# A change to a kernel

A Trainium2 kernel in Tile. Each change is traced through the code before it is run; then its result is given, and at the end why.

## The inputs

From the reference program:

~~~python
D_MODEL = 1024
BATCH = 1
SEQ = 512
DEPTH = 2
CHUNK = 64
N_EVEN = (DEPTH + 1) // 2
N_ODD = DEPTH // 2
EPS = 1e-6
POOL_WINDOWS = (2, 4, 8, 16)
POOL_GROUP = D_MODEL // 8
POOL_WIDTH = POOL_GROUP * len(POOL_WINDOWS)
SC_WIDTH = D_MODEL // 2
SC_GROUPS = 8
CONV_WIDTH = 3
AB_IN = POOL_WIDTH + 3 * SC_WIDTH
AB_OUT = POOL_WIDTH + SC_WIDTH
GLA_HEADS = 4
GLA_DK = D_MODEL // 2
GLA_DV = D_MODEL
GLA_HK = GLA_DK // GLA_HEADS
GLA_HV = GLA_DV // GLA_HEADS
GLA_RANK = 16
GLA_TAU = 16.0
GLA_IN = 2 * GLA_DK + 2 * GLA_DV + GLA_RANK
D_FF = 2816
kernel_name = "hybrid_pool_shortconv_gla_convffn"
_drawn_inputs = setup_inputs
def setup_inputs(seed: int = 0) -> dict:
    key = jax.random.key(seed)
    ks = jax.random.split(key, 24)
    nrm = jax.random.normal
    f = jnp.float32
    return {
        "x": nrm(ks[0], (BATCH, SEQ, D_MODEL), f),
        "mix_norm": 1.0 + 0.02 * nrm(ks[1], (DEPTH, D_MODEL), f),
        "ffn_norm": 1.0 + 0.02 * nrm(ks[2], (DEPTH, D_MODEL), f),
        "ab_w_in": nrm(ks[3], (N_EVEN, D_MODEL, AB_IN), f) * D_MODEL ** -0.5,
        "pool_w": nrm(ks[4], (N_EVEN, len(POOL_WINDOWS), POOL_GROUP, POOL_GROUP), f) * POOL_GROUP ** -0.5,
        "pool_b": 0.02 * nrm(ks[5], (N_EVEN, POOL_WIDTH), f),
        "pool_scale": 1.0 + 0.02 * nrm(ks[6], (N_EVEN, POOL_WIDTH), f),
        "sc_conv_w": nrm(ks[7], (N_EVEN, CONV_WIDTH, SC_WIDTH), f) * CONV_WIDTH ** -0.5,
        "sc_conv_b": 0.02 * nrm(ks[8], (N_EVEN, SC_WIDTH), f),
        "ab_w_out": nrm(ks[9], (N_EVEN, AB_OUT, D_MODEL), f) * AB_OUT ** -0.5,
        "gla_w_in": nrm(ks[10], (N_ODD, D_MODEL, GLA_IN), f) * D_MODEL ** -0.5,
        "gla_w_g2": nrm(ks[11], (N_ODD, GLA_RANK, GLA_DK), f) * GLA_RANK ** -0.5,
        "gla_b_g": 0.1 * nrm(ks[12], (N_ODD, GLA_DK), f),
        "gla_norm": 1.0 + 0.02 * nrm(ks[13], (N_ODD, GLA_HV), f),
        "gla_w_out": nrm(ks[14], (N_ODD, GLA_DV, D_MODEL), f) * GLA_DV ** -0.5,
        "ffn_w_up": nrm(ks[15], (DEPTH, D_MODEL, 2 * D_FF), f) * D_MODEL ** -0.5,
        "ffn_conv_w": nrm(ks[16], (DEPTH, CONV_WIDTH, D_FF), f) * CONV_WIDTH ** -0.5,
        "ffn_conv_b": 0.02 * nrm(ks[17], (DEPTH, D_FF), f),
        "ffn_w_down": nrm(ks[18], (DEPTH, D_FF, D_MODEL), f) * D_FF ** -0.5,
        "final_norm": 1.0 + 0.02 * nrm(ks[19], (D_MODEL,), f),
    }
def setup_inputs(seed=0):
    import zlib
    import numpy as np
    out = dict(_drawn_inputs(seed))
    spreads = {}
    factors = {'ffn_norm': 2.883,
     'pool_b': 3.753,
     'pool_scale': 4.369,
     'sc_conv_b': 4.108,
     'gla_b_g': 3.266,
     'gla_norm': 6.956,
     'ffn_conv_b': 4.32,
     'final_norm': 2.848}
    for name, (base, spread) in spreads.items():
        noise = np.random.default_rng([zlib.crc32(name.encode()), seed]).standard_normal(out[name].shape)
        drawn = base * np.exp(spread * noise) if base else spread * noise
        out[name] = __import__('jax').numpy.asarray(drawn.astype(out[name].dtype))
    for name, factor in factors.items():
        out[name] = (out[name] * factor).astype(out[name].dtype)
    return out
~~~

## The kernel

This version passes the check below. Parts that the changes do not touch are left out, as marked.

~~~python
from contextlib import ExitStack
import concourse.bass as bass
import concourse.tile as tile
from concourse import mybir
from concourse._compat import with_exitstack
F32 = mybir.dt.float32
F32R = mybir.dt.float32r
I32 = mybir.dt.int32
RSQRT_BITS = float(0x5F3759DF)
AF = mybir.ActivationFunctionType
ALU = mybir.AluOpType
P = 128
T = 512
D = 1024
KD = D // P
# ... lines 16 to 18 left out
CHUNK = 64
NCH = T // CHUNK
NTT = T // P
HEADS = 4
EPS = 1e-6
# ... lines 24 to 28 left out
WBLK = 1024
WPITCH = WBLK + 64
SKEW = 19
# ... lines 32 to 35 left out
H = T // 2
HK = KD // 2
QUARTER = HK * P
TILE_ORDER = (0, 4, 1, 5, 2, 6, 3, 7)
UNIT = 1.364
MM = 0.2272
PAIR = 7 * UNIT
PLAIN = 8 * UNIT
NORM = 0.46
PE_AT = {"p1": 0, "p2": 1, "p6": 3, "p5": 5, "p7": 6, "p4": 9, "p3": 11}
LEFT = {
    "p1": ("a1", 0), "p2": ("a1", 1), "p6": ("s2", 0), "p5": ("s31p", 1), "p7": ("s31p", 0), "p4": ("a2", 1),
    "p3": ("a2", 0),
}
DOWN_SEVEN = ("p1", "p2", "p6", "p5", "p7", "p3", "p4")
PE_AT_FIRST = {"p1": 0, "p2": 1, "p3": 2, "p6": 3, "p5": 4, "p7": 7, "p4": 9}
PE_AT_LAST = {"p1": 0, "p2": 1, "p6": 3, "p5": 5, "p7": 6, "p3": 7, "p4": 8}
HD = HK + 2
NPLAIN = NF - 2 * HD
DOWN_K = (5, 5)
DOWN_AT = (0, 5)
EXTRA = 2 * P
DOWN_UNIT = UNIT * HD / HK
EXTRA_AT = {"a1": (0, 0), "s31p": (0, 2), "s2": (1, 0), "a2": (1, 1)}
DOWN_LEFT = [NPLAIN + i for i in range(HK)] + [NF - 4, NF - 3]
DOWN_RIGHT = [NPLAIN + HK + i for i in range(HK)] + [NF - 2, NF - 1]
NDOWN = 4
VLOW = (1.6, 1.6, 1.6, 1.6)
ROWS = (1.6, 0.6, 3.6)
SILU = 5.6
ROOT = 2.2
L31 = (-1.4, -1.4)
# ... lines 68 to 73 stand in the diff
_n = 0
for _name, _w in (
    ("mix0", 8), ("mix1", 8), ("ffn0", 8), ("ffn1", 8), ("fin", 8),
    ("pool_b", 4), ("pool_scale", 4), ("sc_w", 12), ("sc_b", 4),
    ("b_g", 4), ("gnorm", 2),
    ("fw0", 66), ("fw1", 66), ("fb0", 22), ("fb1", 22),
):
    COLS[_name] = _n
    _n += _w
NCOLS = _n
@with_exitstack
def trunk_kernel(ctx, tc, xT, cols, w_first, w_lead, w_ab, w_pool, w_abo, w_vg, w_qk, w_r, w_g2, w_go, w_up, w_dn, w_ds, w_de, out):
    nc = tc.nc
    V, S, G, PE = nc.vector, nc.scalar, nc.gpsimd, nc.tensor
    cp = ctx.enter_context(tc.tile_pool(name="cp", bufs=1))
    big = ctx.enter_context(tc.tile_pool(name="big", bufs=NBIG))
    wp = ctx.enter_context(tc.tile_pool(name="wp", bufs=3))
    wsp = ctx.enter_context(tc.tile_pool(name="wsp", bufs=4))
    hp = ctx.enter_context(tc.tile_pool(name="hp", bufs=2))
    sp = ctx.enter_context(tc.tile_pool(name="sp", bufs=2))
    ps = ctx.enter_context(tc.tile_pool(name="ps", bufs=8, space=bass.MemoryType.PSUM))
    def slot(dt=F32, name="s"):
        return big.tile([P, T], dt, tag="s", name=name)
    stage = {}
    def open_stage(name, bufs=NSIDE):
        if "stack" in stage:
            stage["stack"].close()
        stage["stack"] = ctx.enter_context(ExitStack())
        stage[name] = stage["stack"].enter_context(tc.tile_pool(name=name, bufs=bufs))
    def side(dt=F32, name="s"):
        return stage["side"].tile([P, T], dt, tag="s", name=name)
    open_stage("side")
    def half(name):
        return hp.tile([P, H], F32, tag="h", name=name)
    def bank(name="ps"):
        return ps.tile([P, T], F32, tag="ps", name=name)
    xall = cp.tile([P, KD * T], F32, tag="x", name="xall")
    x3 = xall.rearrange("p (k t) -> p k t", k=KD)
# ... lines 112 to 115 left out
    def col(name, i=0):
        c = COLS[name] + i
        return colt[:, c : c + 1]
    gains = cp.tile([P, KD], F32, tag="gains", name="gains")
    lead = []
    def lead_load(k0, k1):
        raw = wp.tile([P, WBLK], F32, tag="raw", name="raw_lead")[:, : (k1 - k0) * T]
        src = w_lead[k0 - 1 : k1 - 1].rearrange("k p n -> p k n")
# ... lines 124 to 127 left out
    first = wp.tile([P, WBLK], F32, tag="raw", name="raw_lead")[:, : T + KD]
# ... lines 129 to 146 left out
    ones = cp.tile([P, P], F32, tag="ones", name="ones")
# ... lines 148 to 150 left out
    warm_in = sp.tile([P, 1], F32, tag="warm", name="warm_in", bufs=1)
    S.activation(warm_in, ones[:, 0:1], AF.Abs_reciprocal_sqrt)
    warm = ps.tile([P, T], F32, tag="ps", name="warm")
# ... lines 154 to 157 left out
    eps_t = cp.tile([P, 1], F32, tag="eps", name="eps_t")
# ... lines 159 to 161 left out
    ident = cp.tile([P, P], F32, tag="ident", name="ident")
# ... lines 163 to 167 left out
    def f32(ap):
        return ap.bitcast(F32)
# ... lines 170 to 173 left out
        yield from ((j, k0, kt) for k0, kt in zip(DOWN_AT, DOWN_K) for j in range(4))
        yield from ((j, k0, kt) for j in range(4, KD) for k0, kt in zip(DOWN_AT, DOWN_K))
# ... lines 176 to 193 left out
    order = weight_order()
    ready = []
    loads = []
    fetched = [0]
    def fetch_steps():
        src, kt, n, *skew = next(order)
        fetched[0] += 1
        m = kt * n
        h0 = skew[0] if skew else 0
        raw = wp.tile([P, WBLK], F32, tag="raw", name="raw")[:, :m]
        loads.append(nc.sync.dma_start(raw, src).ins)
        parts = []
        def high():
            parts.append(wsp.tile([P, WPITCH], F32R, tag="hi", name="hi")[:, h0 : h0 + m])
            S.activation(parts[0], raw, AF.Copy)
        def low():
            parts.append(wsp.tile([P, WPITCH], F32R, tag="lo", name="lo")[:, h0 : h0 + m])
            V.tensor_tensor(parts[1], raw, f32(parts[0]), ALU.subtract)
            ready.append([t.rearrange("p (k n) -> p k n", k=kt) for t in parts])
        return high, low
    def fetch():
        high, low = fetch_steps()
        high()
        low()
    def ensure(n):
        while fetched[0] < n:
            fetch()
    def weights():
        while len(ready) <= AHEAD and fetched[0] < NBLOCKS:
            fetch()
        return ready.pop(0)
    pending = []
    done = [0]
    def after(n, fn):
        pending.append((done[0] + n, fn))
    def tick():
        done[0] += 1
        due = [p for p in pending if p[0] <= done[0]]
        for p in due:
            pending.remove(p)
        for p in due:
            p[1]()
    def accumulate(out, wh, wl, ah, al, first=True, last=True, step=None, cut=0, loose=False, each=None):
        n = len(ah)
        if cut:
            accumulate(out, wh, wl, ah[:cut], al[:cut], first, False)
            accumulate(out, wh[:, cut:, :], wl[:, cut:, :], ah[cut:], al[cut:], False, last)
            return
# ... lines 242 to 248 stand in the diff
                    each()
            if step:
                step()
    def project(rhs_h, rhs_l, fl, advance=True, cut=0):
        h, l = weights()
        o = bank(fl)
        accumulate(o, h, l, rhs_h, rhs_l, cut=cut)
        if advance:
            tick()
        return o
    def pre_split(k, gname):
        done = S.activation(xh[k], x[k], AF.Copy, scale=col(gname, k))
        V.scalar_tensor_tensor(xl[k], x[k], col(gname, k), f32(xh[k]), ALU.mult, ALU.subtract)
        return done.ins
    def square_acc(k, acc, ts=slice(0, T), queued=False):
        if k == 0 and ts.start == 0:
            S.activation(acc[:, ts], x[0][:, ts], AF.Square)
            return
        sq = slot(name="sq")
        S.activation(sq[:, ts], x[k][:, ts], AF.Square)
        if queued:
            G.dma_start(acc, sq, accum_op=ALU.add)
        else:
            V.tensor_tensor(acc[:, ts], acc[:, ts], sq[:, ts], ALU.add)
    def rsqrt_small(dst, ssum, n, width, between=None):
        v = sp.tile([P, n], F32, tag=f"v{n}", name="v")
        V.tensor_scalar(v, ssum, 1.0 / width, EPS, ALU.mult, ALU.add)
        y = sp.tile([P, n], F32, tag=f"y{n}", name="y")
        S.activation(y, ssum, AF.Abs_reciprocal_sqrt, bias=eps_t, scale=1.0 / width)
        if between:
            between()
        t = sp.tile([P, n], F32, tag=f"t{n}", name="t")
        V.tensor_tensor(t, y, v, ALU.mult)
        V.scalar_tensor_tensor(t, t, -0.5, y, ALU.mult, ALU.mult)
        V.scalar_tensor_tensor(dst, t, 1.5, y, ALU.add, ALU.mult)
    def norm_wide(acc, width, name="rs"):
        ah, al = slot(F32R, "nh"), slot(F32R, "nl")
        y, t, rs = slot(name="ny"), slot(name="nt"), slot(name=name)
        b = []
        def totals():
            b.append(bank("ss"))
            PE.matmul(b[0], ones_r, ah, start=True, stop=False)
            PE.matmul(b[0], ones_r, al, start=False, stop=True)
        return rs, (
# ... lines 293 to 301 left out
    def spread_small(y, n):
        b = bank("bc")[:, : n * P]
        for c in range(n):
            PE.matmul(
                b[:, c * P : (c + 1) * P], y[:, c : c + 1].broadcast_to([P, P]), ident, start=True, stop=True
            )
        return b
    def sums(acc, c0=0, n=NTT):
# ... lines 310 to 313 left out
    def norm_rows(acc, first, second):
        y4 = sp.tile([P, NTT], F32, tag="y4", name="y4")
        rs = slot(name="rs")
# ... lines 317 to 320 left out
        acc = []
# ... lines 322 to 333 left out
    def scaled(o, rs, tag):
# ... lines 335 to 337 left out
    lo_t, hi_t = slice(0, H), slice(H, T)
    k1, k2 = range(HK), range(HK, KD)
    def mix_parts(i, gname, minus_gain):
        m = {}
        def scale():
# ... lines 343 to 350 left out
        def sums():
# ... lines 352 to 358 left out
        def high():
            m["h"] = {}
            for n in (1, 0):
                m["h"][n] = slot(F32R, "th")
                S.activation(m["h"][n], m["t"][n], AF.Copy)
        def low():
            parts = {}
            for n in (1, 0):
                lo = slot(F32R, "tl")
                V.tensor_tensor(lo, m["t"][n], f32(m["h"][n]), ALU.subtract)
                parts[n] = m["h"][n], lo
            return parts
# ... lines 371 to 382 left out
    def at(t, fn):
        events.append((t, len(events), fn))
# ... lines 385 to 396 left out
        for ins in nc.cur_bb.bb.instructions:
            if ins.engine in planned:
                tail[ins.engine] = ins
    def block(t_load, t_high, t_low):
        steps = []
        at(t_load, lambda: steps.extend(fetch_steps()))
        at(t_high, lambda: steps[0]())
        at(t_low, lambda: steps[1]())
    def seven_weights(src, base, pool, sums, behind=False, lead=None, later=0.0, begin=(26.0, 20.0, 15.4, 9.7), early=0.0, low31=None):
        w = {}
        def load_sum():
            s31 = w["s31"] = stage[pool].tile([P, WBLK], F32, tag="sum", name="s31", bufs=sums)
            part = src[:, None, D : D + QUARTER].broadcast_to([P, 2, QUARTER])
            nc.sync.dma_start(s31.rearrange("p (a n) -> p a n", a=2), part)
        def add_sum():
            part = src.rearrange("p (a n) -> p a n", a=4)[:, 0:4:3, :]
            G.dma_start(w["s31"].rearrange("p (a n) -> p a n", a=2), part, accum_op=ALU.add)
        def load_left():
            w["raw", 0] = wp.tile([P, WBLK], F32, tag="raw", name="raw")
            nc.sync.dma_start(w["raw", 0], src[:, :D])
        def load_right():
            w["raw", 1] = wp.tile([P, WBLK], F32, tag="raw", name="raw")
            nc.sync.dma_start(w["raw", 1][:, QUARTER:], src[:, D + QUARTER :])
        def tiles(kind, wide):
            if wide:
                return wsp.tile([P, WPITCH], F32R, tag=kind, name=kind)[:, SKEW : SKEW + WBLK]
            tag, bufs = "s" + kind[0], 2 if pool == "up" else 1
            return stage[pool].tile([P, T + 64], F32R, tag=tag, name=tag, bufs=bufs)[:, SKEW : SKEW + T]
        def high(name, src, wide=True):
            h = tiles("hi", wide)
            S.activation(h, src(), AF.Copy)
            w[name] = (h, src)
        def low(name, wide=True):
            h, src = w[name]
            lo = tiles("lo", wide)
            V.tensor_tensor(lo, src(), f32(h), ALU.subtract)
            w[name] = (h, lo)
# ... lines 434 to 440 left out
            V.tensor_tensor(s2, w["raw", 0][:, QUARTER:], s2, ALU.subtract)
# ... lines 442 to 464 left out
        for n, (t, step) in enumerate(zip(when, steps)):
# ... lines 466 to 469 left out
        blocks = src.rearrange("p (a n) -> p a n", a=4)
        def load():
            raw = e["raw"] = wp.tile([P, WBLK], F32, tag="raw", name="raw_e")
            if queued:
                nc.sync.dma_start(raw[:, : 2 * EXTRA], src[:, : 2 * EXTRA])
                e["s31"] = raw[:, 2 * EXTRA :].rearrange("p (a n) -> p a n", a=2)
                nc.sync.dma_start(e["s31"], blocks[:, 2:3, :].broadcast_to([P, 2, EXTRA]))
            else:
                nc.sync.dma_start(raw[:, : 3 * EXTRA], src[:, : 3 * EXTRA])
# ... lines 479 to 493 left out
        def part(kind, i, lo, hi):
            if (kind, i) not in e:
                e[kind, i] = wsp.tile([P, WPITCH], F32R, tag=kind, name=f"{kind}_e")[:, SKEW : SKEW + WBLK]
            return e[kind, i][:, lo:hi], e["xe" if i else "raw"][:, lo:hi]
        def high(*args):
            h, raw = part("hi", *args)
            S.activation(h, raw, AF.Copy)
        def low(*args):
            h = part("hi", *args)[0]
            low, raw = part("lo", *args)
            V.tensor_tensor(low, raw, f32(h), ALU.subtract)
        whole, sums_31, left, right = (0, 0, 2 * EXTRA), (0, 2 * EXTRA, WBLK), (1, 0, EXTRA), (1, EXTRA, 3 * EXTRA)
        for t, step in zip(ET if queued else (-10.6, *ET[1:]), (
            load, queued_sum, load_right, lambda: high(*whole), lambda: low(*whole), first_sums, sums,
            lambda: high(*left), lambda: low(*left), lambda: high(*sums_31), lambda: low(*sums_31),
            lambda: high(*right), lambda: low(*right),
        )):
            at(base + t, step)
        return e
    def seven_product(w, b, ops, name, out, first, ts, only=None, low_last=False, extra=None):
        if out not in b:
            b[out] = bank("st" + out)
        piece, side = LEFT[name]
        ks = [slice(side * QUARTER + k * P, side * QUARTER + (k + 1) * P) for k in range(HK)]
        h, lo = [[t[:, c] for c in ks] for t in w[piece]]
        if extra:
            i, c = EXTRA_AT[piece]
            ks = [slice((c + side) * EXTRA + k * P, (c + side) * EXTRA + (k + 1) * P) for k in range(HD - HK)]
            h, lo = [x0 + [extra[e, i][:, c] for c in ks] for x0, e in ((h, "hi"), (lo, "lo"))]
        ah, al = ops[name]()
        for i in range(3) if only is None else (only,):
            wt, a = ((h, ah), (lo, ah), (h, al))[i] if low_last else ((h, ah), (h, al), (lo, ah))[i]
            for k in range(len(a)):
                PE.matmul(
                    b[out][:, ts], wt[k], a[k],
                    start=first and i == 0 and k == 0, stop=i == 2 and k == len(a) - 1,
                    skip_group_check=True,
                )
# ... lines 532 to 535 left out
    def mix_out(name, gname, acc, lead, fetched):
# ... lines 537 to 541 left out
        def part(n, ks, first, last):
            if first:
                o[n] = (bank(name), *ready.pop(0))
            out, h, lo = o[n]
            accumulate(out, h[:, ks, :], lo[:, ks, :], y_h[ks], y_l[ks], first, last, loose=True)
        for ks, first in ((slice(0, 6), True), (slice(6, KD), False)):
# ... lines 548 to 558 left out
        parts = [mix_parts(i, gname, minus) for i in range(HK)]
        sq = {}
        def outputs(n, j, e):
            def low():
                V.scalar_tensor_tensor(xl[j], x[j], col(gname, j), f32(xh[j]), ALU.mult, ALU.subtract)
            def square():
                sq[n] = acc if n == 0 else slot(name="sq")
                S.activation(sq[n], x[j], AF.Square)
                if 0 < n < KD - 1 and n != 2:
                    G.dma_start(acc if n % 2 else sq[2], sq[n], accum_op=ALU.add)
# ... lines 569 to 578 left out
            else:
                _, _, sums, high, split_low = parts[j - HK]
# ... lines 581 to 592 left out
    def ffn(l, acc, mixed, finish, ahead, halves_last=False):
        rs, norm = norm_wide(acc, D)
# ... lines 595 to 608 left out
        def seven(j, base):
            b, q = {}, {}
            w = seven_weights(w_up[l, j], base, "up", 3, j <= 3, j if j < 6 else None, 0.8 if j in (6, 7) else 0.0)
            def product(*args):
                if not rhs:
                    rhs.update(operands(mixed))
                seven_product(w, b, rhs, *args)
            def keep(dst):
                S.activation(dst, b["x"][:, :H], AF.Copy)
# ... lines 618 to 631 left out
            ):
                apart = j in (0, NF - 1)
                if apart and name == "p3":
                    out, first = "w", True
                when = PE_AT_FIRST if j == 0 else PE_AT_LAST if j == NF - 1 else PE_AT
                t = base + when[name] * UNIT + (NORM if j == 0 and when[name] > 4 else 0.0)
                for i in range(3) if j == 0 and name in ("p2", "p3") else (None,):
                    wait = 1.5 * UNIT if (name, i) == ("p2", 2) else (i or 0) * UNIT / 3
                    at(t + wait, lambda a=(name, out, first, ts, i, j == 0 and name in ("p2", "p3")): product(*a))
            late = UNIT + NORM if j == 0 else 0.0
# ... lines 642 to 645 left out
            after = base + PAIR + (NORM + 1.6 if j == 0 else NORM + 0.5 if j == 1 else 0.0)
# ... lines 647 to 655 left out
        def split_m():
            j = len(mh)
            pool = stage["dn"] if j < NDOWN // 2 else big
            mh.append(pool.tile([P, T], F32R, tag="s", name="mh"))
            ml.append(pool.tile([P, T], F32R, tag="s", name="ml"))
            split(mh[j], ml[j], ms[j])
        mixed_m = {}
        def mix_m(i, t):
# ... lines 664 to 669 left out
            def right_part():
# ... lines 671 to 673 left out
                mixed_m["p3", i] = h[:, hi_t], lo[:, hi_t]
            def sums():
                m1, m2 = ms[DOWN_LEFT[i]], ms[DOWN_RIGHT[i]]
                V.tensor_tensor(m1[:, lo_t], m1[:, lo_t], m1[:, hi_t], ALU.subtract)
                V.tensor_tensor(m1[:, hi_t], m2[:, hi_t], m1[:, hi_t], ALU.subtract)
                V.tensor_tensor(m2[:, hi_t], m1[:, lo_t], m2[:, hi_t], ALU.add)
                V.tensor_tensor(m2[:, lo_t], m2[:, hi_t], m2[:, lo_t], ALU.subtract)
            def ta_part():
                h, lo = (xh[i], xl[i]) if i < HK else (slot(F32R, "eh"), slot(F32R, "el"))
                split(h, lo, ms[DOWN_LEFT[i]])
                mixed_m["p5", i] = h[:, lo_t], lo[:, lo_t]
                mixed_m["p7", i] = h[:, hi_t], lo[:, hi_t]
            def tb_part():
                h, lo = (xh[HK + i], xl[HK + i]) if i < HK else (slot(F32R, "eh"), slot(F32R, "el"))
                split(h, lo, ms[DOWN_RIGHT[i]])
                mixed_m["p6", i] = h[:, hi_t], lo[:, hi_t]
                mixed_m["p4", i] = h[:, lo_t], lo[:, lo_t]
            at(t, low_part)
            at(t + 0.4, right_part)
            at(t + 1.1, sums)
            at(t + 3.4, ta_part)
            at(t + 4.0, tb_part)
        for t, part in zip((5.9, 6.3, 7.99 * UNIT, 11.5, 12.0, 12.7, 13.4, 14.1), norm):
            at(t, part)
        def gelu_table():
            ready_in = sp.tile([P, 1], F32, tag="warm", name="warm", bufs=1)
# ... lines 700 to 702 left out
        base = 5 * UNIT
        for j in range(1, NF):
            seven(j, base)
            base += PAIR + NORM * (j == 1)
        base -= PAIR
        at(base + 5.6, lambda: open_stage("dn", NDOWN))
        for t in (5.8, 6.6, 8.0, 10.3, 10.9, 14.5, 15.2, 16.4, 17.6, 18.3):
            at(base + t, split_m)
        for i in range(HD):
            mix_m(i, base + MIXT[i])
        o, late, ops = {}, {}, {}
        def down(j, k0, kt):
            h, lo = ready.pop(0)
            first = j not in o
            if j not in o:
# ... lines 718 to 725 stand in the diff
                o["half"] = bank("dn")
            accumulate(
                o["half"][:, :H], h, lo,
# ... lines 729 to 739 stand in the diff
                b["yz"] = o.get(2 * p)
                out, first, ts = {
                    "p1": ("x", True, lo_t), "p2": ("yz", False, lo_t), "p6": ("x", False, lo_t),
# ... lines 743 to 755 stand in the diff
            at(base + 3 * DOWN_UNIT + 0.1, lambda: keep("kk", hi_t))
            at(base + 4 * DOWN_UNIT + 0.2, lambda: add_p5("kk"))
            at(base + 5 * DOWN_UNIT + 0.1, lambda: keep("uu", hi_t))
            at(base + 5 * DOWN_UNIT + 0.6, lambda: add_p5("uu"))
            at(base + 7 * DOWN_UNIT + 0.1, lambda: keep("uu", lo_t))
            return q
        def add_x(j, out, ts=slice(0, T), queued=False):
            V.tensor_tensor(out, out, rs[:, ts], ALU.mult)
            if queued:
                G.dma_start(x[j], out, accum_op=ALU.add)
            else:
                V.tensor_tensor(x[j][:, ts], out, x[j][:, ts], ALU.add)
        def free_left(p):
            kk = parts[p]["kk"]
            V.tensor_tensor(kk, o[2 * p], kk, ALU.add)
        def add_right(p, queued=False):
# ... lines 772 to 782 stand in the diff
        def plain_down(j, n=None):
            nonlocal t
            while blocks and n != 0 and (blocks[0][0] == j or (j == 0 and blocks[0][0] < 4)):
                jj, k0, kt = blocks.pop(0)
# ... lines 787 to 798 stand in the diff
            t += 7 * DOWN_UNIT
        def done_left(p, then):
            at(t - 1.8, lambda: free_left(p))
            at(then + (2.3 if p < HK - 1 else -1.1), lambda: add_x(2 * p, parts[p]["kk"], queued=False))
            at(then + (4.0 if p < HK - 1 else 0.9), lambda: finish(2 * p))
        def done_right(p, t):
            queued = False
            at(t, lambda: add_right(p, queued))
            at(t + (8.6 if queued else 3.3 if p < HK - 1 else 2.4), lambda: finish(2 * p + 1))
# ... lines 808 to 835 stand in the diff
        run_plan()
    acc = slot(name="acc")
    pus = [bank("pu") for g in range(4)]
    parts = {}
    def lead_split(n):
        raw, k0, k1 = lead[n]
        hi = wsp.tile([P, WPITCH], F32R, tag="hi", name="hi_lead")[:, : (k1 - k0) * T]
        lo = wsp.tile([P, WPITCH], F32R, tag="lo", name="lo_lead")[:, : (k1 - k0) * T]
        if n < 2:
            for c in (slice(0, 2 * P), slice(2 * P, T)):
                V.tensor_copy(hi[:, c], raw[:, c])
            for c in (slice(0, 2 * P), slice(2 * P, T)):
                V.tensor_tensor(lo[:, c], raw[:, c], f32(hi[:, c]), ALU.subtract)
        else:
            split(hi, lo, raw)
        for k in range(k0, k1):
            parts[k] = [t[:, (k - k0) * T : (k - k0 + 1) * T] for t in (hi, lo)]
    def lead_x(k):
        S.activation(xh[k], x[k], AF.Copy, scale=gains[:, k : k + 1])
        V.scalar_tensor_tensor(xl[k], x[k], gains[:, k : k + 1], f32(xh[k]), ALU.mult, ALU.subtract)
    def lead_products(k):
        for i, (w, a) in enumerate(((0, xh), (0, xl), (1, xh)) if k == 2 else ((0, xh), (1, xh), (0, xl))):
            for g in range(4):
                PE.matmul(
                    pus[g], parts[k][w][:, g * P : (g + 1) * P], a[k],
                    start=k == 0 and i == 0, stop=k == KD - 1 and i == 2,
                )
    with tc.manual_schedule(engines=set(planned)):
        V.tensor_copy(gains, first[:, :KD])
# ... lines 865 to 870 left out
        for n in range(2, 5):
            k = lead[n][1]
            if n == 2:
                lead_x(k)
                square_acc(k - 2, acc)
# ... lines 876 to 887 left out
        rs, norm = norm_wide(acc, D)
        for step in norm[:2]:
# ... lines 890 to 925 left out
    pw_raw = wp.tile([P, WBLK], F32, tag="raw", name="raw_pw")[:, : 4 * P]
# ... lines 927 to 944 left out
    acc = slot(name="acc")
# ... lines 946 to 955 left out
    acc = total[0]
# ... lines 957 to 984 left out
    rs = slot(name="rs")
# ... lines 986 to 1011 left out
        S.activation(e, e, AF.Exp, scale=-1.0)
    def log_gate2(h):
        e = heads[h]["e"]
        S.activation(e, e, AF.Ln, bias=1.0)
# ... lines 1016 to 1035 left out
        S.activation(bc, bc, AF.Exp, scale=1.0 / 16.0)
        S.activation(ek, ek, AF.Exp, scale=1.0 / 16.0)
# ... lines 1038 to 1066 left out
    wide = [P, NTT, CHUNK]
# ... lines 1068 to 1109 left out
        high, low = heads[h]["att"]
# ... lines 1111 to 1116 left out
        high, low = [t[:, : T - P] for t in heads[h]["kt"]]
# ... lines 1118 to 1126 left out
        kt = q.pop("kt")
# ... lines 1128 to 1146 left out
    def out_norm(h, t, root=2.2):
# ... lines 1148 to 1183 left out
    def out_gate(h, e, t, split):
# ... lines 1185 to 1187 left out
        def high():
            y_h[i] = slot(F32R, "yh")
            S.activation(y_h[i], sil[i], AF.Copy)
        def low():
            y_l[i] = slot(F32R, "yl")
            V.tensor_tensor(y_l[i], sil[i], f32(y_h[i]), ALU.subtract)
# ... lines 1194 to 1196 left out
    def mix_in_plan(i, t, last=4.2):
        scale, _, sums, high, low = mix_parts(i, "mix1", minus_gain)
# ... lines 1199 to 1217 left out
    first = True
    for b, (n, ks) in enumerate(zip(VG_COLS, VG_K)):
        k0 = 0
        for i, kt in enumerate(ks):
# ... lines 1222 to 1247 left out
    def pair(src, kind, h, between=None, early=0.0, begin=(26.0, 20.0, 15.4, 9.7), calm=None, low31=None):
# ... lines 1249 to 1252 left out
        left, right = ("q", "k") if kind == "qk" else ("r", "n")
        def product(name):
            if not pair_ops:
                pair_ops.update(operands(mixed))
            out, first, ts = {
                "p1": ("x", True, lo_t), "p2": ("yz", True, lo_t), "p6": ("x", False, lo_t),
                "p5": ("z", True, lo_t), "p7": ("x", False, lo_t), "p3": ("yz", False, hi_t),
                "p4": ("x", False, lo_t),
            }[name]
            seven_product(w, b, pair_ops, name, out, first, ts)
        def keep(tile, ts):
            if tile not in q:
                q[tile] = slot(name=tile)
            S.activation(q[tile][:, ts], b["x"][:, lo_t], AF.Copy)
        def add_p5(tile):
            V.tensor_tensor(q[tile][:, hi_t], b["z"][:, lo_t], q[tile][:, hi_t], ALU.add)
# ... lines 1269 to 1297 left out
        else:
            late = 1.5 if h == 2 else 0.15
# ... lines 1300 to 1317 left out
    def head_out(h, root=2.2):
# ... lines 1319 to 1352 left out
    head_rows(1)
    head_out(3, 2.6)
    pair(w_r, "r", 2, early=3.4)
    head_gates(1, 4.5, 1.5)
    pair(w_r, "r", 3, {1: (lambda: head_rows(2),), 5: (lambda: head_rows(3),)}, 1.2, (20.0, 14.5, 13.0, 9.0), 1)
    head_gates(2, -5.0, 1.5)
    head_gates(3, 3.0, 1.5)
    for i in range(2):
        block(t - 9.5 + 2.5 * i, t - 6.0 + 3.5 * i, t - 4.8 + 4.0 * i)
    run_plan()
    acc = slot(name="acc")
    open_stage("up")
# ... lines 1365 to 1443 stand in the diff
            V.tensor_scalar(res[1], to[c][1], y2[:, c : c + 1], None, ALU.mult)
# ... lines 1445 to 1456 stand in the diff
    k = w.shape[0] // P
    b = w.shape[1] // n
    return w.reshape(k, P, b, n).transpose(2, 1, 0, 3).reshape(b, P, k * n)
def kernel(**inputs):
    import numpy as np
    import concourse.bacc as _bacc
    from concourse.bass_utils import run_bass_kernel_spmd as _run
    a = {k: np.asarray(v) for k, v in inputs.items()}
    def chunks(v):
        return v.reshape(-1, P).T
    cols = np.concatenate(
        [chunks(a["mix_norm"][0]), chunks(a["mix_norm"][1]), chunks(a["ffn_norm"][0]), chunks(a["ffn_norm"][1]),
# ... lines 1469 to 1471 left out
        axis=1,
    )
    gw = a["gla_w_in"][0]
    vg = np.concatenate([gw[:, 1024:1280], gw[:, 3072:3088], gw[:, 1280:2048]], axis=1).reshape(KD, P, VG)
    parts, c0 = [], 0
    for n, ks in zip(VG_COLS, VG_K):
        k0 = 0
        for kt in ks:
            parts.append(vg[k0 : k0 + kt, :, c0 : c0 + n].transpose(1, 0, 2).reshape(P, kt * n))
            k0 += kt
        c0 += n
    g2 = np.zeros((STACK, T), a["gla_w_g2"].dtype)
# ... lines 1484 to 1486 left out
    for l in range(2):
        b = _blocks(a["ffn_w_up"][l], P)
        up.append(np.concatenate([b[NF:], b[:NF]], axis=2))
    host = {
        "xT": a["x"][0].T,
        "cols": cols,
        "w_first": np.concatenate([chunks(a["mix_norm"][0]), a["ab_w_in"][0][:P, : 4 * P]], axis=1),
        "w_lead": a["ab_w_in"][0][P:, : 4 * P].reshape(KD - 1, P, 4 * P),
        "w_ab": _blocks(a["ab_w_in"][0][:, 4 * P :], P),
        "w_pool": a["pool_w"][0].transpose(1, 0, 2).reshape(P, 4 * P),
        "w_abo": _blocks(a["ab_w_out"][0], P),
        "w_vg": np.concatenate(parts, axis=1),
        "w_qk": np.concatenate([_blocks(gw[:, :512], P), _blocks(gw[:, 512:1024], P)], axis=2),
        "w_r": _blocks(gw[:, 2048:3072], P).reshape(HEADS, 2, P, D).transpose(0, 2, 1, 3).reshape(HEADS, P, 2 * D),
        "w_g2": g2,
        "w_go": _blocks(a["gla_w_out"][0], P),
        "w_up": np.stack(up),
        "w_dn": np.stack([_blocks(a["ffn_w_down"][l][: NPLAIN * P], P) for l in range(2)]),
        "w_ds": np.stack([
            _blocks(a["ffn_w_down"][l][NPLAIN * P : NPLAIN * P + D], P).reshape(HK, 2, P, D).transpose(0, 2, 1, 3).reshape(HK, P, 2 * D)
            for l in range(2)
        ]),
        "w_de": np.stack([
            _blocks(a["ffn_w_down"][l][NPLAIN * P + D :], P).reshape(HK, 2, P, 4 * P).transpose(0, 2, 1, 3).reshape(HK, P, 8 * P)
            for l in range(2)
        ]),
    }
    nc = _bacc.Bacc("TRN2", target_bir_lowering=False, num_devices=1, dynamic_dma_scratch_size=2048)
    arrays, args = {}, []
    for name, v in host.items():
        v = np.ascontiguousarray(v)
        arrays[f"in_{name}"] = v
        args.append(nc.dram_tensor(f"in_{name}", v.shape, mybir.dt.from_np(v.dtype), kind="ExternalInput").ap())
    for i, (shape, dtype) in enumerate(_OUTS):
        dt = mybir.dt.from_np(np.dtype(dtype))
        args.append(nc.dram_tensor(f"out_{i}", shape, dt, kind="ExternalOutput").ap())
    with tile.TileContext(nc) as tc:
# ... lines 1524 to 1528 stand in the diff
~~~

## The check

Each version is built for the chip and then run in the instruction-level simulator with its race detector on. The run must end, and the outputs must be finite and agree with the reference within bounds. A version can fail by a data race, a semaphore race, a deadlock, NaN or inf, wrong values, a read of memory that it has not written, or a refusal by the build. The simulator fills memory that was never written with NaN and refuses most reads of bytes that still belong to an earlier tile. Tile gives a tile its slot at its first write; tiles of one tag take their slots in the order in which the code first writes them, while other ready work may be reordered; a deadlock over slots is found when the kernel is built.

## Change 1, to the kernel above

~~~diff
--- before.py
+++ after.py
@@ -68,6 +68,12 @@
 KEYS = 1.6
 GATE = 3.0
 MIXL = 5.8
+HALF_AT = ((11.0, 5.2, 4.0), (13.0, 4.2, 3.0))
+LEFT_AT = 2.6
+RIGHT_AT = 0.3
+EARLY = (0, 2)
+SPREAD = 5
+TURNED = 3
 MIXT = (19.6, 25.3, 31.0, 36.7, 42.4, 48.1)
 ET = (-16.0, -11.5, -9.0, -3.2, -1.7, 0.0, 0.7, 2.2, 2.25, 2.4, 4.4, 5.3, 7.6)
 COLS = {}
@@ -242,7 +248,8 @@
         for i, (w, a) in enumerate(((wh, ah), (wh, al), (wl, ah))):
             for k in range(n):
                 PE.matmul(
-                    out, w[:, k, :], a[k], start=first and i == 0 and k == 0, stop=last and i == 2 and k == n - 1,
+                    out, w[k] if isinstance(w, list) else w[:, k, :], a[k],
+                    start=first and i == 0 and k == 0, stop=last and i == 2 and k == n - 1,
                     skip_group_check=loose,
                 )
                 if each:
@@ -718,8 +725,6 @@
                 o[j] = bank("dn")
             accumulate(o[j], h, lo, mh[k0 : k0 + kt], ml[k0 : k0 + kt], first, k0 + kt == NPLAIN, loose=True)
         def down_half(half, k0, kt):
-            if half == 0:
-                late[k0] = ready.pop(0)
             h, lo = late[k0]
             ts = slice(half * H, half * H + H)
             if k0 == 0:
@@ -729,11 +734,11 @@
                 [m[:, ts] for m in mh[k0 : k0 + kt]], [m[:, ts] for m in ml[k0 : k0 + kt]],
                 k0 == 0, k0 + kt == NPLAIN, each=tick,
             )
-        def down_seven(p, base):
+        def down_seven(p, base, in_halves=False):
             w = seven_weights(w_ds[l, p], base, "dn", 2, begin=(23.5, 15.5, 11.0, 6.2))
             extra = extra_weights(w_de[l, p], base, p == 0)
             b, q = {}, {}
-            def product(name):
+            def product(name, only=None):
                 if not ops:
                     for n in LEFT:
                         ops[n] = lambda n=n: [[mixed_m[n, i][e] for i in range(HD)] for e in range(2)]
@@ -743,13 +748,15 @@
                     "p5": ("z", True, lo_t), "p7": ("x", False, lo_t), "p3": ("yz", False, hi_t),
                     "p4": ("x", False, lo_t),
                 }[name]
-                seven_product(w, b, ops, name, out, first, ts, extra=extra)
+                seven_product(w, b, ops, name, out, first, ts, only, extra=extra)
             def keep(tile, ts):
                 if tile not in q:
                     q[tile] = slot(name=tile)
                 S.activation(q[tile][:, ts], b["x"][:, lo_t], AF.Copy)
             def add_p5(tile):
                 V.tensor_tensor(q[tile][:, hi_t], b["z"][:, lo_t], q[tile][:, hi_t], ALU.add)
+            if in_halves:
+                return q, b, product, keep, add_p5
             for n, name in enumerate(DOWN_SEVEN):
                 at(base + n * DOWN_UNIT, lambda name=name: product(name))
             at(base + 1 * DOWN_UNIT + 0.1, lambda: keep("kk", lo_t))
@@ -772,11 +779,85 @@
             uu = parts[p]["uu"]
             V.tensor_tensor(uu, o[2 * p + 1], uu, ALU.subtract)
             add_x(2 * p + 1, uu, queued=queued)
-        def early_right(p):
-            j = 2 * p + 1
-            q = parts[p]
-            V.tensor_tensor(q["uu"], q["uu"], rs, ALU.mult)
-            V.tensor_tensor(x[j], x[j], q["uu"], ALU.subtract)
+        def last_pair(p, base):
+            left, right = 2 * p, 2 * p + 1
+            q, b, product, keep, add_p5 = down_seven(p, base, True)
+            now = base
+            def step(us, fn):
+                nonlocal now
+                at(now, fn)
+                now += us
+            def half_block(n, half):
+                k0, kt = DOWN_AT[n], DOWN_K[n]
+                if half == 0:
+                    for d, fn in zip(HALF_AT[n], kept_block(n)):
+                        at(now - d, fn)
+                step(1.5 * kt * MM, lambda: down_half(half, k0, kt))
+            rest = []
+            def kept_block(n):
+                parts, side = [], P * (DOWN_K[0] - 2)
+                def load():
+                    src, kt, wide, _ = next(order)
+                    fetched[0] += 1
+                    parts.append(wp.tile([P, WBLK], F32, tag="raw", name="raw")[:, : kt * wide])
+                    loads.append(nc.sync.dma_start(parts[0], src).ins)
+                def high():
+                    if not rest:
+                        rest.append(slot(F32R, "rest"))
+                    parts.append(stage["dn"].tile([P, WBLK], F32R, tag="sum", name="kept", bufs=2))
+                    S.activation(parts[1][:, : 5 * P], parts[0], AF.Copy)
+                def low():
+                    raw, h = parts
+                    more = rest[0][:, 2 * n * P : 2 * n * P + 2 * P]
+                    V.tensor_tensor(h[:, 5 * P :], raw[:, :side], f32(h[:, :side]), ALU.subtract)
+                    V.tensor_tensor(more, raw[:, side:], f32(h[:, side : 5 * P]), ALU.subtract)
+                    blocks = h.rearrange("p (k n) -> p k n", n=P), more.rearrange("p (k n) -> p k n", n=P)
+                    late[DOWN_AT[n]] = blocks[0][:, :5, :], [blocks[0][:, 5 + k, :] if k < 3 else blocks[1][:, k - 3, :] for k in range(5)]
+                return load, high, low
+            def left_half(ts):
+                kk = q["kk"][:, ts]
+                V.tensor_tensor(kk, o[left][:, ts], kk, ALU.add)
+                add_x(left, kk, ts)
+            def right_low():
+                uu = q["uu"][:, lo_t]
+                V.tensor_tensor(uu, b["x"][:, lo_t], rs[:, lo_t], ALU.mult)
+                V.tensor_tensor(x[right][:, lo_t], x[right][:, lo_t], uu, ALU.subtract)
+            def right_high():
+                uu = q["uu"][:, hi_t]
+                V.tensor_tensor(uu, uu, rs[:, hi_t], ALU.mult)
+                V.tensor_tensor(x[right][:, hi_t], x[right][:, hi_t], uu, ALU.subtract)
+            step(DOWN_UNIT, lambda: product("p1"))
+            at(now + 0.1, lambda: keep("kk", lo_t))
+            step(DOWN_UNIT, lambda: product("p2"))
+            step(DOWN_UNIT, lambda: product("p6"))
+            at(now + 0.1, lambda: keep("kk", hi_t))
+            at(now + LEFT_AT, lambda: left_half(lo_t))
+            at(now + LEFT_AT + 1.3, lambda: finish("left", lo_t))
+            step(DOWN_UNIT, lambda: product("p5"))
+            at(now + 0.2, lambda: add_p5("kk"))
+            step(DOWN_UNIT, lambda: product("p7"))
+            at(now + 0.1, lambda: keep("uu", hi_t))
+            at(now + 0.6, lambda: add_p5("uu"))
+            at(now + 0.7, lambda: finish("table"))
+            half_block(0, 0)
+            at(now + RIGHT_AT, right_high)
+            step(DOWN_UNIT, lambda: product("p4"))
+            at(now + 0.1, right_low)
+            half_block(1, 0)
+            at(now + 0.1, lambda: add_x(right, o["half"][:, :H], lo_t))
+            at(now + 1.1, lambda: finish("right"))
+            for i in (0, 1):
+                step(DOWN_UNIT / 3, lambda i=i: product("p3", i))
+            step(0.9, lambda: finish("sums"))
+            step(DOWN_UNIT / 3, lambda: product("p3", 2))
+            at(now + 0.1, lambda: left_half(hi_t))
+            at(now + 0.9, lambda: finish("left", hi_t))
+            at(now - 0.01, lambda: after(SPREAD, lambda: finish("spread")))
+            half_block(0, 1)
+            at(now + 0.1, lambda: finish("scale", EARLY))
+            half_block(1, 1)
+            at(now + 0.4, lambda: add_x(right, o["half"][:, :H], hi_t))
+            at(now + 0.5, lambda: finish("end"))
         t = base + 9 * UNIT
         blocks = list(down_blocks())
         parts = {}
@@ -787,12 +868,8 @@
                 n = n and n - 1
                 first = t < base + 9.5 * UNIT
                 block(t - (16.0 if jj < 6 else 13.0), t - (9.3 if first else 8.0 if jj == 5 else 6.0 if jj < 5 else 5.2), t - (7.0 if first else 6.5 if jj == 5 else 4.5 if jj < 5 else 4.0))
-                if halves_last and jj == KD - 1:
-                    at(t, lambda a=(0, k0, kt): down_half(*a))
-                    t += 1.5 * kt * MM
-                else:
-                    at(t, lambda a=(jj, k0, kt): down(*a))
-                    t += 3 * kt * MM
+                at(t, lambda a=(jj, k0, kt): down(*a))
+                t += 3 * kt * MM
         def sevens(p):
             nonlocal t
             parts[p] = down_seven(p, t)
@@ -808,28 +885,21 @@
         plain_down(0)
         plain_down(4)
         plain_down(5)
-        order = ((6, 0), (6, 1), (6, 1), (7, 2))
-        for p, (j, n) in enumerate(order):
+        down_order = ((6, 0), (6, 1), (6, 1), (7, 2))
+        for p, (j, n) in enumerate(down_order):
+            if halves_last and p == HK - 1:
+                last_pair(p, t)
+                break
             sevens(p)
             gap = 1.5 * n * NPLAIN * MM if p < HK - 1 else 0.0
             done_left(p, t + gap)
             if p < HK - 1:
                 done_right(p, t + gap + 4.9)
-            elif halves_last:
-                at(t + 0.5, lambda: early_right(p))
             else:
                 for i in range(KD - 2):
                     at(t - 2.6 + 1.25 * i, lambda i=i: pre_split(i, "mix1"))
             plain_down(j, n)
-        if halves_last:
-            at(t, lambda: add_x(KD - 1, o["half"][:, :H], lo_t))
-            at(t, lambda: finish(KD - 1, 0))
-            for k0, kt in zip(DOWN_AT, DOWN_K):
-                at(t, lambda a=(1, k0, kt): down_half(*a))
-                t += 1.5 * kt * MM
-            at(t, lambda: add_x(KD - 1, o["half"][:, :H], hi_t))
-            at(t, lambda: finish(KD - 1, 1))
-        else:
+        if not halves_last:
             done_right(HK - 1, t + 0.3)
         for i in range(ahead):
             block(t - 8.0 + 2 * i, t - 6.0 + 2.5 * i, t - 4.5 + 2.5 * i)
@@ -1365,79 +1435,61 @@
     ready_in = sp.tile([P, 1], F32, tag="warm", name="warm", bufs=1)
     tc.keep_in_program_order(S.activation(ready_in, ones[:, 0:1], AF.Abs_reciprocal_sqrt))
     mixed = mix_out("go", "ffn1", acc, 2, 2)
-    squares = []
+    squares, half_squares = [], {}
     first_out = out[0]
     second_out = out[1].rearrange("(t a) b -> t (a b)", a=KD // 2)
-    tokens, factors = [], []
-    def last(j, half=None):
-        if not squares:
-            squares.append(slot(name="acc"))
-        acc = squares[0]
-        if half is None:
-            square_acc(j, acc)
-            S.activation(x[j], x[j], AF.Copy, scale=col("fin", j))
-            if j == KD - 2:
-                table = sp.tile([P, 1], F32, tag="warm", name="warm", bufs=1)
-                S.activation(table, ones[:, 0:1], AF.Abs_reciprocal_sqrt)
-            return
-        ts = slice(half * 256, half * 256 + 256)
-        sq = slot(name="sq")[:, :256]
-        S.activation(sq, x[j][:, ts], AF.Square)
-        y2 = sp.tile([P, 2], F32, tag="y2", name="y2")
-        b = []
-        def part(i, t):
-            if not b:
-                b.append(bank("ss"))
+    lo_t, hi_t = slice(0, T // 2), slice(T // 2, T)
+    scaled = {}
+    def totals(pieces):
+        b = bank("ss")
+        for i, t in enumerate(pieces):
             for c in range(2):
                 PE.matmul(
-                    b[0][:, c : c + 1], t[:, c * P : (c + 1) * P], ones[:, 0:1],
-                    start=i == 0 and c == 0, stop=i == 1, skip_group_check=True,
+                    b[:, c : c + 1], t[:, c * P : (c + 1) * P], ones[:, 0:1],
+                    start=i == 0 and c == 0, stop=i == len(pieces) - 1, skip_group_check=True,
                 )
-        def root():
-            y = sp.tile([P, 2], F32, tag="v2", name="y")
-            t = sp.tile([P, 2], F32, tag="t2", name="t")
-            S.activation(y, b[0][:, :2], AF.Abs_reciprocal_sqrt, bias=eps_t, scale=1.0 / D)
-            V.scalar_tensor_tensor(t, b[0][:, :2], D * EPS, y, ALU.add, ALU.mult)
-            V.scalar_tensor_tensor(t, t, -0.5 / D, y, ALU.mult, ALU.mult)
-            V.scalar_tensor_tensor(y2, t, 1.5, y, ALU.add, ALU.mult)
-        if half == 0:
-            S.activation(x[j][:, ts], x[j][:, ts], AF.Copy, scale=col("fin", j))
-            def both():
-                part(0, acc[:, ts])
-                part(1, sq)
-                root()
-            def spread():
-                tokens.append(spread_small(y2, 2))
-                factors.append(y2)
-                scale_first((0,))
-            after(14, both)
-            after(23, spread)
-            return
-        xf = slot(name="xf")[:, :256]
-        V.tensor_scalar(xf, x[j][:, ts], col("fin", j), None, ALU.mult)
-        scale_first((2, 4))
+        return b
+    def root(b):
+        y2 = sp.tile([P, 2], F32, tag="y2", name="y2")
+        y = sp.tile([P, 2], F32, tag="v2", name="y")
+        t = sp.tile([P, 2], F32, tag="t2", name="t")
+        S.activation(y, b[:, :2], AF.Abs_reciprocal_sqrt, bias=eps_t, scale=1.0 / D)
+        V.scalar_tensor_tensor(t, b[:, :2], D * EPS, y, ALU.add, ALU.mult)
+        V.scalar_tensor_tensor(t, t, -0.5 / D, y, ALU.mult, ALU.mult)
+        V.scalar_tensor_tensor(y2, t, 1.5, y, ALU.add, ALU.mult)
+        return y2
+    def square(j, ts):
+        if j not in half_squares:
+            half_squares[j] = slot(name="sq")
+        sq = half_squares[j][:, ts]
+        S.activation(sq, x[j][:, ts], AF.Square)
+        return sq
+    def gained(j, ts):
+        S.activation(x[j][:, ts], x[j][:, ts], AF.Copy, scale=col("fin", j))
+    def scale_first(ks):
+        b = scaled["tokens"]
+        for k in ks:
+            o3 = x3[:, k : k + 2, lo_t]
+            V.tensor_tensor(o3, o3, b[:, None, : T // 2].broadcast_to([P, 2, T // 2]), ALU.mult)
+            nc.sync.dma_start(first_out[k * P : (k + 2) * P, :].rearrange("(a p) t -> p a t", p=P), o3)
+    def last_half():
+        j = KD - 1
+        sq = square(j, hi_t)
+        xf = slot(name="xf")[:, : T // 2]
+        V.tensor_scalar(xf, x[j][:, hi_t], col("fin", j), None, ALU.mult)
+        scale_first(tuple(k for k in range(0, KD, 2) if k not in EARLY))
         to = [[bank("to") for e in range(2)] for c in range(2)]
         def turn(k):
             for c in range(2):
-                at = ts.start + c * P
+                at = hi_t.start + c * P
                 src = xf[:, c * P : (c + 1) * P] if k == j else x[k][:, at : at + P]
                 PE.transpose(to[c][k // 4][:, k % 4 * P : k % 4 * P + P], src, ident)
-        for k in range(5):
+        for k in range(TURNED):
             turn(k)
-        part(0, acc[:, ts])
-        part(1, sq)
-        first_rows = bank("tf")
-        for c in range(2):
-            for k in range(KD - 2, KD):
-                PE.transpose(first_rows[:, (2 * c + k - KD + 2) * P :][:, :P], x[k][:, c * P : (c + 1) * P], ident)
-        for k in range(5, KD):
+        sums = totals((squares[0][:, hi_t], half_squares[KD - 2][:, hi_t], sq))
+        for k in range(TURNED, KD):
             turn(k)
-        root()
-        first = slot(name="first")
-        for c in range(2):
-            cs = slice(2 * c * P, 2 * c * P + 2 * P)
-            S.activation(first[:, cs], first_rows[:, cs], AF.Copy, scale=factors[0][:, c : c + 1])
-        nc.sync.dma_start(first_out[D - 2 * P :, :].rearrange("(c p) n -> p c n", c=2), first.rearrange("p (c n) -> p c n", c=2))
+        y2 = root(sums)
         for c in range(2):
             res = [slot(name="res") for e in range(2)]
             S.activation(res[0], to[c][0], AF.Copy, scale=y2[:, c : c + 1])
@@ -1445,12 +1497,32 @@
             for e in range(2):
                 queue = nc.scalar if c and not e else nc.sync
                 queue.dma_start(second_out[c * P : (c + 1) * P, e * T : (e + 1) * T], res[e])
-    def scale_first(ks):
-        ts, b = slice(0, 256), tokens[0]
-        for k in ks:
-            o3 = x3[:, k : k + 2, ts]
-            V.tensor_tensor(o3, o3, b[:, None, :256].broadcast_to([P, 2, 256]), ALU.mult)
-            nc.sync.dma_start(first_out[k * P : (k + 2) * P, :].rearrange("(a p) t -> p a t", p=P), o3)
+    def last(what, arg=None):
+        if not squares:
+            squares.append(slot(name="acc"))
+        acc = squares[0]
+        if what == "table":
+            table = sp.tile([P, 1], F32, tag="warm", name="warm", bufs=1)
+            S.activation(table, ones[:, 0:1], AF.Abs_reciprocal_sqrt)
+        elif what == "left":
+            sq = square(KD - 2, arg)
+            if arg == lo_t:
+                V.tensor_tensor(acc[:, arg], acc[:, arg], sq, ALU.add)
+            gained(KD - 2, arg)
+        elif what == "right":
+            square(KD - 1, lo_t)
+            gained(KD - 1, lo_t)
+        elif what == "sums":
+            scaled["y2"] = root(totals((acc[:, lo_t], half_squares[KD - 1][:, lo_t])))
+        elif what == "spread":
+            scaled["tokens"] = spread_small(scaled["y2"], 2)
+        elif what == "scale":
+            scale_first(arg)
+        elif what == "end":
+            last_half()
+        else:
+            square_acc(what, acc)
+            S.activation(x[what], x[what], AF.Copy, scale=col("fin", what))
     ffn(1, acc, mixed, last, 0, True)
 _OUTS = [((2, D, T // 2), "float32")]
 def _blocks(w, n):
@@ -1524,5 +1596,4 @@
         trunk_kernel(tc, *args)
     r = _run(nc, [arrays], core_ids=[0])
     o = r.results[0]["out_0"]
-    first = np.concatenate([o[0][: D - 2 * P].T, o[0][D - 2 * P :]], axis=1)
-    return np.concatenate([first, o[1].reshape(T // 2, D)])[None]
+    return np.concatenate([o[0].T, o[1].reshape(T // 2, D)])[None]
~~~

### Trace

1. Hunks in order.
 - Timing constants: HALF_AT, LEFT_AT, RIGHT_AT, EARLY, SPREAD, TURNED.
 - `accumulate` accepts a list of weight slices.
 - `down_half` no longer pops `ready`.
 - `down_seven` gains `in_halves`, and `product` gains `only`.
 - `last_pair` replaces `early_right`. It touches tag "sum" of stage "dn", tag "raw", big slot `rest`, PSUM banks x, z, o[6], half, and rows x[6], x[7].
 - `plain_down` loses its halves branch. The local `order` becomes `down_order`, and the loop breaks into `last_pair` at p=3.
 - `last` is rebuilt around `totals`, `root`, `square`, `scale_first` and `last_half`. `half_squares` and `scaled` are new; the "tf" bank and `first` slot go.
 - The host no longer splits o[0].

2. Names. `kept_block` calls `next(order)`. The old `order = (...)` inside `ffn` would have shadowed the generator, and the rename to `down_order` removes that. `now` is declared nonlocal in `step`. `blocks` in `low` is local and leaves the outer list alone. `scaled = {}` rebinds a trunk function of the same name, so a later call of `scaled(...)` would fail. No printed line calls the function after that point; any caller in left-out lines cannot be seen.

3. Which blocks does the generator still hold? `down_order` is (6,0), (6,1), (6,1), (7,2). p=0 takes no block of column 6, p=1 the first and p=2 the second. The loop breaks at p=3, so two blocks of j=7 remain, and `kept_block` draws exactly two. With b the base of the last pair and DOWN_UNIT = 1.364*6/4 = 2.046, half_block(0,0) falls at b+10.23 and half_block(1,0) at b+13.98. Loads are at b-0.77 and b+0.98, after the last column-6 load near b-16.4, so the draw order holds. `src, kt, wide, _ = next(order)` needs a four-element item; the yield is left out. `fetch_steps` permits a skew entry there, but the printed lines do not show that this item has one.

4. Kept layout: kt=5, wide=128, raw 640 columns, `side` = 384. `h[:, :640]` holds highs and `h[:, 640:1024]` lows of raw 0:384. `more` is 256 columns holding lows of raw 384:640, at rest 0:256 for n=0 and 256:512 for n=1. The list takes `blocks[0][:, 5..7]` and `blocks[1][:, 0..1]`, where `more` has two blocks. Every slice is in range and written before use: high b+5.03, low b+6.23, first product b+10.23; second high b+9.78, low b+10.98, product b+13.98. The second half reads the same `late` entries. `w[k] if isinstance(w, list)` picks [P,128] slices. Closed.

5. Does "sum" with two slots block? First writes come as s31 for p=0, 1, 2, 3, then kept0 and kept1. kept0 needs the slot of p=2's s31, which fed products already finished. kept1 is written at b+9.78. p=3's s31 feeds s31p, whose last product, p7, begins at b+8.18, so its split precedes that. Both are [P, WBLK] in four bytes with bufs=2, so the pool does not grow. No cycle appears in printed lines.

6. Does "raw" with three slots block? kept0's load waits for one of raw left, raw right or raw_e. Left feeds a1 and s2, needed by p1 and p6 at b+0 and b+4.09, and the subtraction for a2 at b-0.3, all before kept0's ACT copy at b+5.03. raw_e is last read by the sums_31 low at b+4.4, before kept1's copy at b+9.78. The tag of `xe` is left out. If it sits here, its last read is b+7.6, still before b+9.78. The wide hi/lo pool gets no new tile. This is plausible but not wholly provable.

7. Product sums. x accumulates p1, p6, p7, p4; yz is o[6]. Left low needs p1+p2: keep("kk", lo_t) follows p1, and `left_half(lo_t)` comes at b+8.74, after p2 at b+2.05. Left high needs p1+p6+p5 and p3: keep follows p6, add_p5 follows p5, and `left_half(hi_t)` comes after p3's third part. Right high uses x after p7 plus z. Right low reads x directly after p4. The old order ran p3 before p4, but they write different banks, so the swap changes no sum. `right_low` and `right_high` subtract rs times these, and the two `add_x` calls add rs times o["half"]; together they equal the old (o - uu)*rs. VectorE takes one PSUM input in each instruction, which the Trainium skill's PSUM page requires. Closed.

8. `only`: parts 0, 1, 2 of p3 run once each and in order, all with `first=False`, into o[6], whose bits its plain blocks set. "sums" between them writes another bank, so its start cannot clear o[6]'s bits; the PSUM page confines the clear to one bank. o["half"] is rebound at half_block(0,1), after the low `add_x` event at the end of half_block(1,0). Closed.

9. Norm totals. `finish(4)` falls at b+4.0 and `finish(5)` at b+8.2, both before "left" low at about b+10.04, so acc low holds rows 0 to 5 and then gains row 6. "sums" adds row 7 low, squared in "right" after `right_low` and `add_x`. For the high half, acc holds rows 0 to 5, `half_squares[6][hi]` is written by "left" hi, and row 7's `sq` comes in `last_half`. All eight rows count once. `left_half` precedes each square, and squares precede the in-place `gained`.

10. Is `tokens` set before `scale_first`? `after(SPREAD)` registers at now-0.01; half_block(0,1) has 15 matmuls, each calling `tick`, so "spread" fires at the fifth. `scaled["y2"]` exists from "sums". "scale" comes after the block. EARLY covers rows 0 to 3, and the filter gives (4, 6) in `last_half`. All 1024 rows of the first half are gained, scaled and stored. The host transposes o[0] accordingly.

11. In `last_half`, turns 0 to 6 read gained x high and turn 7 reads `xf`; TURNED=3 splits them 0..2 and 3..7. Four "to" banks receive 128-column pieces, and `root(sums)` follows. `at` and `sums` are shadowed only locally.

12. PSUM: x, z, o[6], half, ss, half1, bc make seven before the `to` banks. x is freed by `right_low`, z by add_p5, o[6] by `left_half(hi_t)`, ss by `root`. At the end half1, bc, four `to` and one ss fit in eight, and the frees precede those writes in program order. Big slots gain `rest` and held squares while `first` and transient squares go; the 22 ms tiles are spent by then. NBIG is not printed, so no sum can be formed.

13. Weighing. Dataflow, layout and names close. What stays open is the unseen generator item and slot timing in "raw". The riskiest new access is the kept weights in "sum", read twice by the half blocks. `late[DOWN_AT[n]] = ...` and the earlier s31 reads close it. The forecast is a pass.

Verdict before the run: it passes the check (chance of passing: 77 in 100).

### Result

The version passed the check.

## Why change 1 passed

A near version deadlocked:

~~~text
DeadlockException: Deadlock detected!
Tile hi_11815 (needed by I-11816, InstActivation from kernel.py::214) is waiting for a slot of tag 'hi' (without tag= or offset=, a tile's tag is its name) of pool 'wsp' (bufs=4); all of that tag's slots are held by hi_11733, hi_11809, hi_e_11720, hi_e_11780.
If the tiles on a line above must be live at the same time, raise bufs= for their tag or give some of them another tag.
  line 1557, in kernel: with tile.TileContext(nc) as tc:
~~~

From that version to this one (the hunks that bear on the fault; 3 others are left out):

~~~diff
--- before.py
+++ after.py
@@ -249,5 +249,6 @@
             for k in range(n):
                 PE.matmul(
-                    out, w[:, k, :], a[k], start=first and i == 0 and k == 0, stop=last and i == 2 and k == n - 1,
+                    out, w[k] if isinstance(w, list) else w[:, k, :], a[k],
+                    start=first and i == 0 and k == 0, stop=last and i == 2 and k == n - 1,
                     skip_group_check=loose,
                 )
@@ -725,6 +726,4 @@
             accumulate(o[j], h, lo, mh[k0 : k0 + kt], ml[k0 : k0 + kt], first, k0 + kt == NPLAIN, loose=True)
         def down_half(half, k0, kt):
-            if half == 0:
-                late[k0] = ready.pop(0)
             h, lo = late[k0]
             ts = slice(half * H, half * H + H)
@@ -792,6 +791,28 @@
                 k0, kt = DOWN_AT[n], DOWN_K[n]
                 if half == 0:
-                    block(*(now - d for d in HALF_AT[n]))
+                    for d, fn in zip(HALF_AT[n], kept_block(n)):
+                        at(now - d, fn)
                 step(1.5 * kt * MM, lambda: down_half(half, k0, kt))
+            rest = []
+            def kept_block(n):
+                parts, side = [], P * (DOWN_K[0] - 2)
+                def load():
+                    src, kt, wide, _ = next(order)
+                    fetched[0] += 1
+                    parts.append(wp.tile([P, WBLK], F32, tag="raw", name="raw")[:, : kt * wide])
+                    loads.append(nc.sync.dma_start(parts[0], src).ins)
+                def high():
+                    if not rest:
+                        rest.append(slot(F32R, "rest"))
+                    parts.append(stage["dn"].tile([P, WBLK], F32R, tag="sum", name="kept", bufs=2))
+                    S.activation(parts[1][:, : 5 * P], parts[0], AF.Copy)
+                def low():
+                    raw, h = parts
+                    more = rest[0][:, 2 * n * P : 2 * n * P + 2 * P]
+                    V.tensor_tensor(h[:, 5 * P :], raw[:, :side], f32(h[:, :side]), ALU.subtract)
+                    V.tensor_tensor(more, raw[:, side:], f32(h[:, side : 5 * P]), ALU.subtract)
+                    blocks = h.rearrange("p (k n) -> p k n", n=P), more.rearrange("p (k n) -> p k n", n=P)
+                    late[DOWN_AT[n]] = blocks[0][:, :5, :], [blocks[0][:, 5 + k, :] if k < 3 else blocks[1][:, k - 3, :] for k in range(5)]
+                return load, high, low
             def left_half(ts):
                 kk = q["kk"][:, ts]
~~~

The easiest break is slots of tag "hi" in pool `wsp` (bufs=4). The near version fed `half_block` through `block(...)`, so `fetch_steps` took a "hi" slot. The message shows such a tile waiting while the four slots were held by hi_11733, hi_11809 and two hi_e tiles.

Likely cycle: with b the base of the last pair, that copy sits on ScalarE at b+10.23-5.2 = b+5.03. ScalarE's order is pinned here by `tc.manual_schedule(engines=set(planned))`. Both extra tiles are still needed behind it. One receives `high(*right)` at b+5.3. The other serves p7 at b+8.18, which writes x only after `keep("kk", hi_t)` at b+6.24 has read it. So the wait blocks the ScalarE work that would free slots. The message names the holders, not this chain, nor what the other two are.

This version writes the highs to `stage["dn"].tile([P, WBLK], F32R, tag="sum", name="kept", bufs=2)`, with lows in the same tile and `rest`. No "hi" or "lo" slot is taken. The two "sum" slots come from the sums of p=2 and p=3, done with by then. `down_half` reads `late[k0]`, and `accumulate` accepts the list of lows. That a tile's slot must be free at its first write comes from the check's text.

On a chip. No chip run of this version is shown, and a pass in the simulator leaves that open.

The trace in hindsight. The forecast was right. Step 5 decided it with the "sum" slots: kept0 follows p=2's sum and kept1 follows p=3's. Step 6 noted that "The wide hi/lo pool gets no new tile", which is the protection, but never asked what a "hi" slot would have cost at b+5.03, so the real risk was touched and not argued. The passing build settles the slot doubts of steps 5, 6 and 12, the four-element `next(order)` item of step 3 and the reused name `scaled` of step 2. Steps 2, 3, 6 and 12 rested partly on left-out lines, step 12 also on an unprinted NBIG.

To carry over. When a weight block must stay live across two uses inside a product that already fills a small tag, check which later instructions on the same engine, if its order is pinned, must run before that tag's holders can be freed.
